# A change to a kernel

A Trainium2 kernel in Tile. Each change is traced through the code before it is run; then its result is given, and at the end why.

## The inputs

From the reference program:

~~~python
D_MODEL = 2048
BATCH = 1
SEQ = 256
DEPTH = 1
PLE_DIM = 256
R_HEADS = 16
R_HEAD = 64
R_WIDTH = R_HEADS * R_HEAD
DECAY_LORA = 64
AAA_LORA = 64
GATE_LORA = 160
R_GN_EPS = 64e-5
RWKV_COLS = 3 * R_WIDTH + DECAY_LORA + AAA_LORA + GATE_LORA
M_HEADS = 8
M_QK = 64
M_V = 128
M_WIDTH = M_HEADS * M_V
CONV_K = 4
CHUNK = 128
M_NORM_EPS = 1e-6
MLSTM_COLS = 2 * M_HEADS * M_QK + 2 * M_WIDTH + 2 * M_HEADS
GATE_COLS = 2 * D_MODEL
IN_COLS = RWKV_COLS + MLSTM_COLS + GATE_COLS
N_GROUPS = 4
EXPERTS_PER_GROUP = 8
N_EXPERTS = N_GROUPS * EXPERTS_PER_GROUP
TOP_K = 2
D_EXPERT = 512
MOE_BLOCK = 128
LN_EPS = 1e-5
ALPHA = (2 * DEPTH) ** 0.25
BETA = (8 * DEPTH) ** -0.25
kernel_name = 'hybrid_rwkv7_mlstm_hmoe_block'
F32 = jnp.float32
~~~

The reference program's inputs, by name, type and shape:

~~~text
x: float32 [1, 256, 2048]
p: float32 [1, 1, 256, 256]
w_in: float32 [1, 2048, 10544]
mu_shift: float32 [1, 3360]
w0: float32 [1, 1024]
w_w2: float32 [1, 64, 1024]
a0: float32 [1, 1024]
w_a2: float32 [1, 64, 1024]
w_g2: float32 [1, 160, 1024]
k_k: float32 [1, 1024]
k_a: float32 [1, 1024]
r_k: float32 [1, 16, 64]
lnx_w: float32 [1, 1024]
lnx_b: float32 [1, 1024]
conv_w: float32 [1, 4, 1024]
conv_b: float32 [1, 1024]
i_bias: float32 [1, 8]
f_bias: float32 [1, 8]
mh_w: float32 [1, 1024]
b_gate: float32 [1, 4096]
w_br: float32 [1, 1024, 2048]
w_bm: float32 [1, 1024, 2048]
w_out: float32 [1, 2048, 2048]
ln1_w: float32 [1, 2048]
ln1_b: float32 [1, 2048]
w_rg: float32 [1, 2048, 4]
b_rg: float32 [1, 4]
w_re: float32 [1, 2048, 32]
b_re: float32 [1, 32]
w_gate: float32 [1, 32, 2048, 512]
w_up: float32 [1, 32, 2048, 512]
w_down: float32 [1, 32, 512, 2048]
w_pg: float32 [1, 2048, 2048]
w_ple: float32 [1, 256, 2048]
ln2_w: float32 [1, 2048]
ln2_b: float32 [1, 2048]
~~~

## The kernel

This version passes the check below. Parts that the changes do not touch are left out, as marked.

~~~python
import math
from contextlib import ExitStack
import numpy as np
import concourse.bass as bass
import concourse.tile as tile
from concourse import mybir
from concourse._compat import with_exitstack
FT = mybir.dt.float32
FR = mybir.dt.float32r
I32 = mybir.dt.int32
AF = mybir.ActivationFunctionType
OP = mybir.AluOpType
AX = mybir.AxisListType
ENG = mybir.EngineType
D = 2048
T = 256
NE = 32
ALPHA = 2.0 ** 0.25
CDEC = math.exp(-0.5)
_VEC = {}
_n = 0
for _name, _w in (("mu_r", 8), ("mu_k", 8), ("mu_v", 8), ("mu_l", 3), ("w0", 8), ("a0", 8), ("k_k", 8),
# ... lines 23 to 26 left out
NVEC = _n
_CST = {}
# ... lines 29 to 34 left out
NCST = _n
# ... lines 36 to 39 left out
    def put(name, a):
        c[:, _CST[name]:_CST[name] + a.shape[1]] = a
# ... lines 42 to 59 left out
def _selectors():
    s = np.zeros((8, 8, 128), np.float32)
    for h in range(8):
        s[h, h, :] = 1.0
    return s.reshape(8, 1024)
PG_AT = (-1, 1, 4, 8, 10, 12, 14, 16, 18, 20)
NPG = 206
AHEAD = 4
PLE_K = (6, 8, 8, 8)
LN2_POOL = (1, 3, 5, 7)
HOOK_GU, HOOK_LN, HOOK_IT = (-10, -5, 1, 7), 12, 17
Y_M1, Y_TG = (0, 1), (0, 1)
Y_PRO = (1, 1, 1, 2, 1, 1, 2, 2, 1, 1, 1, 1, 1, 2, 1, 2)
def _carve(t, off, *dims, p0=0, p1=128):
    n = int(np.prod(dims))
    ap = t[p0:p1, off:off + n]
    if len(dims) > 1:
        names = "abcde"[:len(dims)]
        ap = ap.rearrange("p (%s) -> p %s" % (" ".join(names), " ".join(names)),
                          **{m: d for m, d in zip(names, dims)})
    return ap
@with_exitstack
def hybrid_block(ctx: ExitStack, tc: tile.TileContext, xt, xp, vec, cst, sel8, rows, ln1c, pt, w_lora, w_rkv, w_qk,
# ... lines 83 to 85 left out
    pe, act, dve, pool, sp = nc.tensor, nc.scalar, nc.vector, nc.gpsimd, nc.sync
    mm = pe.matmul
    sb = ctx.enter_context(tc.tile_pool(name="sb", bufs=1))
    ps = ctx.enter_context(tc.tile_pool(name="ps", bufs=1, space=bass.MemoryType.PSUM))
    ctx.enter_context(tc.manual_schedule())
    def dump(name, ap):
        if dbg is not None and name in dbg:
            sp.dma_start(dbg[name], ap)
    def bank2():
        return ps.tile([128, 2, 512], FT, name="dps", tag="d", bufs=2)
    def bank():
        return ps.tile([128, 512], FT, name="mps", tag="m", bufs=4)
    def big(i, dt=FT):
        return sb.tile([128, 4096], dt, name=f"B{i}", tag=f"B{i}")
    B = [big(i, FR if i in (2, 7, 8, 9) else FT) for i in range(12)]
    M = sb.tile([128, 1024], FT, name="M")
    C = sb.tile([128, NCST], FT, name="C")
    V = sb.tile([128, NVEC], FT, name="V")
    V1 = sb.tile([128, 35], FT, name="V1")
    sm = sb.tile([128, 160], FT, name="sm")
    def passing(dt=FT):
        return sb.tile([128, 1280], dt, name="R", tag="R")
    R0 = passing()
    def cst_(name, w=None, o=0):
        return C[:, _CST[name] + o:_CST[name] + o + (w or 128)]
    def v_(name, i):
        return V[:, _VEC[name] + i:_VEC[name] + i + 1]
    ident = cst_("ident")
# ... lines 114 to 136 left out
    def unit(kind, srcs, nk, ncol, mv, evac):
        u = len(units)
        units.append((kind, nk, ncol, mv, evac))
        for k in range(0, nk, 2):
            loads.append([s[:, k:k + 2, :] for s in srcs])
            subs.extend([(u, k, len(loads) - 1), (u, k + 1, len(loads) - 1)])
    def issue(n):
        while state["dma"] < min(n, len(loads)):
            i = state["dma"]
            o = 0
            for s in loads[i]:
                w = s.shape[-1]
                sp.dma_start(wraw[i % 4][:, :, o:o + w], s)
                o += w
            state["dma"] += 1
            if i in between:
                between[i]()
    def split(n):
        while state["split"] < min(n, len(subs)):
            i = state["split"]
            u, k, d = subs[i]
            ncol = units[u][2]
            src, h = wraw[d % 4][:, k % 2, :ncol], wh[i % 4][:, :ncol]
            act.activation(h, src, AF.Copy)
            dve.tensor_tensor(wl[i % 4][:, :ncol], src, h.bitcast(FT), op=OP.subtract)
            if k % 2 == 1:
                issue(d + 5)
            state["split"] += 1
    mixers, evacs = [], []
    clock = {"wait": 0}
    def empty(n=1, every=False):
        while n and evacs:
            try:
                next(evacs[0])
                n -= 1
            except StopIteration:
                evacs.pop(0)
        assert n or not evacs or not every
# ... lines 175 to 190 left out
    def drain():
        empty(100, True)
        while mixers:
            try:
                next(mixers[0])
            except StopIteration:
                mixers.pop(0)
# ... lines 198 to 245 left out
    Q = _carve(F1, 1548, 2, 256)
    Kp = _carve(F1, 2060, 2, 256)
    PR = _carve(K1, 0, 2, 2, 2, 128)
# ... lines 249 to 252 left out
    QK = _carve(K1, 3072, 2, 256)
# ... lines 254 to 257 left out
    BA = _carve(K2, 0, 2, 4, 4, 128)
    TG = _carve(K0, 0, 2, 4, 2, 64)
# ... lines 260 to 268 left out
    def shift_mix(dst, src, mu, omu):
        act.activation(dst, src, AF.Identity, bias=0.0, scale=omu)
        dve.scalar_tensor_tensor(dst[:, 1:], src[:, :255], mu, dst[:, 1:], op0=OP.mult, op1=OP.add)
    def chunk_of(p_, c):
        return p_[:, c // 2, (c % 2) * 256:(c % 2) * 256 + 256]
    def vm(name, i):
        return v_(name, i), V1[:, _VEC[name] + i:_VEC[name] + i + 1]
    def evac_lora(p_):
        mu, omu = vm("mu_l", 0)
        shift_mix(zl, chunk_of(p_, 0), mu, omu)
        mu, omu = vm("mu_l", 1)
        shift_mix(zg0, chunk_of(p_, 1), mu, omu)
        mu, omu = vm("mu_l", 2)
        shift_mix(zg1, chunk_of(p_, 2)[:32], mu[:32], omu[:32])
        act.activation(igfg, chunk_of(p_, 2), AF.Copy)
        yield
        act.activation(zl[:64], zl[:64], AF.Tanh)
        act.activation(zg0, zg0, AF.Sigmoid)
        act.activation(zg1, zg1, AF.Sigmoid)
    def evac_rk(g):
        def f(p_):
            while free["zr"] < g - 1:
                yield
            for c in range(2):
                shift_mix(zr[:, c], chunk_of(p_, c), *vm("mu_r", 2 * g + c))
                yield
                shift_mix(zk[:, c], chunk_of(p_, 2 + c), *vm("mu_k", 2 * g + c))
                yield
            if g:
                mixers.append(rwkv(g))
        return f
    def evac_v(g):
        def f(p_):
            while free["zv"] < g - 1:
                yield
            for c in range(4):
                shift_mix(zv[:, c // 2, c % 2], chunk_of(p_, c), *vm("mu_v", 2 * g + c))
                yield
            if g == 0:
                mixers.append(rwkv(0))
        return f
    def pairs(out_, lhsT, rhs):
        for i in range(2):
            r = slice(64 * i, 64 * i + 64)
            mm(out_[r], lhsT[r], rhs[r], start=True, stop=True)
# ... lines 314 to 319 left out
        pw, pa, pg = bank(), bank(), bank()
# ... lines 321 to 346 left out
        dve.tensor_tensor(cs, cs, mid.to_broadcast([128, 4, 129]), op=OP.subtract)
# ... lines 348 to 385 left out
        for tb in range(2):
# ... lines 387 to 400 left out
        for tb in range(2):
# ... lines 402 to 456 left out
        for tb in range(2):
# ... lines 458 to 465 left out
        for tb in range(2):
# ... lines 467 to 522 left out
        py = bank()
# ... lines 524 to 535 left out
        dve.tensor_tensor(lo_, yT, hi.bitcast(FT), op=OP.subtract)
        free["y"] = g
        yield 1
    def norm(ys, tb):
        n = len(ys)
        for q, y in enumerate(ys):
            m = mean[:, tb, q::n]
            dve.tensor_reduce(m, y, axis=AX.X, op=OP.add)
            dve.tensor_scalar(m, m, -1.0 / 64, None, op0=OP.mult)
            dve.tensor_tensor(yN[:, tb, q::n], y, m[:, :, None].to_broadcast([128, 4 // n, 64]), op=OP.add)
        act.activation(ysq[:, tb], yN[:, tb], AF.Square)
        dve.tensor_reduce(rstd[:, tb], ysq[:, tb], axis=AX.X, op=OP.add)
        act.activation(rstd[:, tb], rstd[:, tb], AF.Sqrt, scale=1.0 / 64, bias=eps_r)
        dve.reciprocal(rstd[:, tb], rstd[:, tb])
        dve.tensor_tensor(yN[:, tb], yN[:, tb], rstd[:, tb, :, None].to_broadcast([128, 4, 64]), op=OP.mult)
# ... lines 551 to 568 left out
    sel = _carve(K1, 768, 8, 128, p1=8)
# ... lines 570 to 578 left out
        def f(p_):
            while free["zr"] < 3:
                yield
            for c in range(4):
                src, d, i = chunk_of(p_, c), dst[:, c], 4 * w + c
                act.activation(d, src, AF.Identity, scale=v_("cw3", i), bias=v_("conv_b", i))
                for j in range(1, 4):
                    dve.scalar_tensor_tensor(d[:, j:], src[:, :256 - j], v_("cw%d" % (3 - j), i), d[:, j:],
                                             op0=OP.mult, op1=OP.add)
                yield
            act.activation(sgq, dst, AF.Sigmoid)
            dve.scalar_tensor_tensor(dst, dst, 1.0 if w == 0 else 0.125, sgq, op0=OP.mult, op1=OP.mult)
        return f
    def evac_mv(w):
        def f(p_):
            while free["Q"] < 3:
                yield
            for tb in range(2):
                act.activation(vm_[:, tb, 4 * w:4 * w + 4, :128], p_[:, tb].rearrange("p (h n) -> p h n", h=4),
                               AF.Copy)
                yield
            if w == 0:
                pool.memset(vm_[:, :, :, 128:129], 1.0)
            else:
                mixers.append(mlstm())
        return f
    def evac_o(w):
        def f(p_):
            for b in range(2):
                act.activation(so[:, 4 * w + 2 * b:4 * w + 2 * b + 2].rearrange("p c t -> p (c t)"), p_[:, b],
                               AF.Sigmoid)
                yield
            free["o"] = w
        return f
    def mlstm():
# ... lines 614 to 619 left out
        for tb in range(2):
            pe.transpose(pc[:, tb * 128:tb * 128 + 128], igfg[:, tb * 128:tb * 128 + 128], ident)
        for tb in range(2):
# ... lines 623 to 644 left out
        for tb in range(2):
# ... lines 646 to 650 left out
        for tb in range(2):
# ... lines 652 to 657 left out
        held = {}
        def scores(h):
            c, n = h // 2, slice(64 * (h % 2), 64 * (h % 2) + 64)
            e = ew[h % 2]
            p0 = bank()
            held[h] = [p0]
            mm(p0[:, 256:], sel[:, h, :], Mrow, start=True, stop=True)
            mm(p0[:, :256], kT[n, c, :128], qT[n, c, :], start=True, stop=True)
            dve.tensor_scalar(e[:, :256], p0[:, 256:], gcol[:, 0, h:h + 1], 0.0, op0=OP.add, op1=OP.min)
            dve.tensor_scalar(e[:, 256:], p0[:, 384:], gcol[:, 1, h:h + 1], 0.0, op0=OP.add, op1=OP.min)
            act.activation(e, e, AF.Exp)
        def scores_late(h):
            c, n = h // 2, slice(64 * (h % 2), 64 * (h % 2) + 64)
            held[h].append(bank())
            mm(held[h][1][:, :128], kT[n, c, 128:], qT[n, c, 128:], start=True, stop=True)
        def finish(h):
            e = ew[h % 2]
            p0, p1 = held[h]
            ed = e.rearrange("p (a b) -> p a b", b=128)
            dve.tensor_tensor(ed[:, ::2, :], ed[:, ::2, :], cst_("tri")[:, None, :].to_broadcast([128, 2, 128]),
                              op=OP.mult)
            dve.tensor_tensor(e[:, :256], e[:, :256], p0[:, :256], op=OP.mult)
            dve.tensor_tensor(e[:, 256:], e[:, 256:], p1[:, :128], op=OP.mult)
        def values(h):
            e = ew[h % 2]
            pn = held[h][1][:, 128:386]
            mm(pn[:, :129], e[:, :128], vm_[:, 0, h, :], start=True, stop=True)
            mm(pn[:, 129:], e[:, 128:256], vm_[:, 0, h, :], start=True, stop=False)
            mm(pn[:, 129:], e[:, 256:], vm_[:, 1, h, :], start=False, stop=True)
            pn2 = pn.rearrange("p (s n) -> p s n", s=2)
            dve.scalar_tensor_tensor(den[:, :, None], pn2[:, :, 128:129], -1.0, mcol[:, :, h:h + 1], op0=OP.mult,
                                     op1=OP.max)
            dve.tensor_tensor(den[:, :, None], den[:, :, None], pn2[:, :, 128:129], op=OP.max)
            dve.reciprocal(den, den)
        def copy_out(h):
            pn2 = held.pop(h)[1][:, 128:386].rearrange("p (s n) -> p s n", s=2)
            for tb in range(2):
                act.activation(hN[:, tb, h, :], pn2[:, tb, :128], AF.Copy, scale=den[:, tb:tb + 1])
        def spread(h):
            for tb in range(2):
                dve.bn_stats(hst, hN[:, tb, h, :])
                dve.bn_aggr(hmv[:, tb, h], hst)
# ... lines 700 to 722 left out
        for h2 in range(5):
# ... lines 724 to 733 left out
            for j in range(2):
                for tb in range(2):
                    pe.transpose(py[:, j * 256 + tb * 128:j * 256 + tb * 128 + 128], hN[:, tb, 2 * h2 + j, :],
                                 ident)
            for j in range(2):
                h = 2 * h2 + j
                dve.scalar_tensor_tensor(yTm[:, j], py[:, j * 256:j * 256 + 256], v_("mh_w", h), so[:, h],
                                         op0=OP.mult, op1=OP.mult)
            hi, lo_ = ymh[:, 2 * h2:2 * h2 + 2], yml[:, 2 * h2:2 * h2 + 2]
            act.activation(hi, yTm, AF.Copy)
            dve.tensor_tensor(lo_, yTm, hi.bitcast(FT), op=OP.subtract)
            yield 1
    def evac_gate(u):
        def f(p_):
            for c in range(4):
                i = 4 * u + c
                act.activation(gates[i // 16][:, i % 16], chunk_of(p_, c), AF.Sigmoid, bias=v_("b_gate", i))
                yield
        return f
    fl = lambda a: a.rearrange("p c t -> p (c t)")
    ym, mix, xa = [], [], []
    def evac_br(u):
        def f(p_):
            for b in range(2):
                gt = fl(gates[0][:, 4 * u + 2 * b:4 * u + 2 * b + 2])
                dve.tensor_tensor(gt, gt, p_[:, b], op=OP.mult)
                yield
        return f
    def evac_bm(u):
        def f(p_):
            if u == 0:
                mix.extend(_carve(big(i, FR), 0, 16, 256) for i in (4, 5))
            for b in range(2):
                i = 4 * u + 2 * b
# ... lines 768 to 772 left out
                hi = fl(mix[0][:, i:i + 2])
                act.activation(hi, gr, AF.Copy)
                dve.tensor_tensor(fl(mix[1][:, i:i + 2]), gr, hi.bitcast(FT), op=OP.subtract)
                yield
        return f
    stats = _carve(sm, 16, 2, 4, 6)
    def evac_out(u):
        def f(p_):
            x1, xres = xa
            for tb in range(2):
                o = slice(512 * u, 512 * u + 512)
                dve.scalar_tensor_tensor(x1[:, tb, o], xres[:, tb, o], ALPHA, p_[:, tb], op0=OP.mult,
                                         op1=OP.add)
                dve.bn_stats(stats[:, tb, u], x1[:, tb, o])
                yield
        return f
    wg_ = [None] * 12
    def place(i):
        if wg_[i] is None:
            wg_[i] = big(i)
        return wg_[i]
    def expert(e):
        return 8 * (e % 4) + e // 4
    QS = (2, 1, 0, 3)
    gus = [(e, q) for e in range(NE) for q in QS]
    gu_free = [0, 1, 2, 3]
    gu_at, gu_place = {}, {}
    def load_gu(n=8):
        while n and gu_free and len(gu_at) < len(gus):
            n -= 1
            e, q = gus[len(gu_at)]
            gu_place[e, q] = gu_free.pop(0)
            w = gu_at[e, q] = place(gu_place[e, q])
            for j, src in enumerate((w_gate, w_up)):
                s = src[expert(e)].rearrange("(p k) f -> p (k f)", k=16)
                sp.dma_start(w[:, j * 2048:j * 2048 + 2048], s[:, q * 2048:q * 2048 + 2048])
    ring = []
    for e in range(NE):
        ring += [("pg", PG_AT.index(e - 1), 0)] if e - 1 in PG_AT else []
        ring += [("dn", e, 0), ("dn", e, 1)]
    loaded = [0]
    def item(*key):
        return place((10, 5, 6, 7)[ring.index(key) % 4])
    def load_items(n):
        for kind, e, q in ring[loaded[0]:loaded[0] + n]:
            w = item(kind, e, q)
            if kind == "dn":
                s = w_down[expert(e)].rearrange("(c p) n -> p c n", p=128)
                w = w.rearrange("p (c n) -> p c n", c=2)
                for c in range(2) if e == NE - 1 else (slice(0, 2),):
                    sp.dma_start(w[:, c], s[:, 2 * q:2 * q + 2][:, c])
            else:
                sp.dma_start(w[:, :18 * NPG], w_pg[e])
        loaded[0] += n
    lnr = _carve(B[11], 0, 2, 2048)
    lnc = _carve(sm, 128, 2, 16)
    def load_lnr():
        sp.dma_start(sm[:, 128:160], ln1c)
        for i in range(2):
            sp.dma_start(lnr[:, i], rows[i:i + 1, :].to_broadcast([128, 2048]))
    xm = (xh, xl)
    def u_rk(g):
        unit("T", [w_rkv[0, g], w_rkv[1, g]], 16, 512, xm, evac_rk(g))
    def u_v(g):
        unit("T", [w_rkv[2, g], w_rkv[2, g + 1]], 16, 512, xm, evac_v(g))
    def u_gt(*us):
        for u in us:
            unit("T", [w_gt[u]], 16, 512, xm, evac_gate(u))
# ... lines 841 to 855 left out
    for w in range(2):
        unit("T", [w_o[w]], 16, 512, xm, evac_o(w))
    n_in = len(units)
    for u in range(4):
        unit("T", [w_br[u]], 8, 512, (yrh, yrl), evac_br(u))
    n_br = len(units)
    for u in range(4):
        unit("T", [w_bm[u]], 8, 512, ym, evac_bm(u))
    n_bm = len(units)
    n_ld = len(loads)
    for u in range(4):
        unit("N", [w_out[u]], 16, 512, mix, evac_out(u))
# ... lines 868 to 871 left out
    for q in range(4):
        sp.dma_start(xraw[:, 4 * q:4 * q + 4], xt[:, 4 * q:4 * q + 4])
        if q < 3:
            issue(q + 1)
        if q == 0:
            sp.dma_start(V, vec)
    sp.dma_start(C, cst)
    pool.dma_start(lwt, lw[0])
    pool.dma_start(lg1t, lg1[0])
    pool.dma_start(ifbt.rearrange("p w h -> p (w h)"), ifb.to_broadcast([128, 16]))
    def vec_ready():
        pool.memset(Gf.rearrange("p a b c -> p (a b c)"), 0.0)
        dve.tensor_scalar(V1[:, :27], V[:, :27], -1.0, 1.0, op0=OP.mult, op1=OP.add)
        dve.tensor_scalar(V1[:, 27:], V[:, _VEC["k_a"]:_VEC["k_a"] + 8], -1.0, 1.0, op0=OP.mult, op1=OP.add)
    def part_x(q):
        s = slice(4 * q, 4 * q + 4)
        act.activation(xh[:, s], xraw[:, s], AF.Copy)
        dve.tensor_tensor(xl[:, s], xraw[:, s], xh[:, s].bitcast(FT), op=OP.subtract)
    part_x(0)
    at_step.update({1: lambda: part_x(1), 4: lambda: part_x(2), 8: lambda: part_x(3), 10: vec_ready})
    pool.memset(resets, 1.0)
    pool.memset(resets[:, :, 0:1], 0.0)
    pool.memset(BA.rearrange("p a b c d -> p (a b c d)"), 0.0)
    run(n_in)
    run(n_br)
    drain()
    rw = passing()
    wrt = _carve(rw, 0, 16, 36)
    brt = _carve(rw, 576, 36)
    ptT = _carve(M, 256, 2, 256)
    sp.dma_start(wrt, w_rt)
    sp.dma_start(ptT, pt)
    sp.dma_start(brt, b_rt.to_broadcast([128, 36]))
    run(n_bm)
    x1 = _carve(big(8), 0, 2, 2048)
    acc = _carve(big(9), 0, 2, 2048)
    xa.extend((x1, acc))
    for tb in range(2):
        sp.dma_start(acc[:, tb], xp[tb * 128:tb * 128 + 128, :])
    run(len(units))
    empty(100, True)
    load_items(3)
    mv = sm[:, 8:12].rearrange("p (s w) -> p s w", s=2)
    nmu = sm[:, 15:16]
    for tb in range(2):
# ... lines 917 to 919 left out
        if tb == 0:
            dve.scalar_tensor_tensor(nmu, mv[:, 0, 0:1], -1.0, mv[:, 0, 1:2], op0=OP.mult, op1=OP.mult)
    x1T = _carve(big(4), 0, 16, 256)
    plt = bank()
    for q in range(4):
        o = slice(512 * q, 512 * q + 512)
        act.activation(x1[:, 0, o], x1[:, 0, o], AF.Identity, scale=mv[:, 0, 1:2], bias=nmu)
        dve.tensor_scalar(x1[:, 1, o], x1[:, 1, o], mv[:, 1, 0:1], mv[:, 1, 1:2], op0=OP.subtract, op1=OP.mult)
    def logits(k):
        j = k % 4
        for i in range(2):
            mm(plt[32 * j:32 * j + 32, 256 * i:256 * i + 256], wrt[:, k, 4 * i:4 * i + 32], x1T[:, k, :],
               start=k < 4 and i == 0, stop=k >= 12 and i == 1)
    for q in range(4):
        for half in range(2):
            pt_ = bank()
            for j in range(2):
                k = 4 * q + 2 * half + j
                for tb in range(2):
                    pe.transpose(pt_[:, j * 256 + tb * 128:j * 256 + tb * 128 + 128],
                                 x1[:, tb, k * 128:k * 128 + 128], ident)
            for j in range(2):
                k = 4 * q + 2 * half + j
# ... lines 943 to 948 left out
        for tb in range(2):
# ... lines 950 to 960 left out
    for tb in range(2):
# ... lines 962 to 964 left out
    for tb in range(2):
        act.activation(acc[:, tb].rearrange("t (p k) -> t k p", k=16),
                       x1[:, tb].rearrange("t (k p) -> t k p", k=16), AF.Copy, scale=ALPHA)
    def ple(u, pp=None):
        n = min(NPG, D - NPG * u)
        o = slice(NPG * u, NPG * u + n)
        w, wp = (_carve(item("pg", u, 0), *a) for a in ((0, 16, NPG), (16 * NPG, 2, NPG)))
        halves = lambda b: b.rearrange("p (s n) -> p s n", s=2)[:, :, :n]
        pd = bank2() if u else None
        pp = halves(pd[:, 0] if u else pp)
        k0 = 0
        for k1 in PLE_K * (u == 0) + (16,):
            for k in range(k0, k1):
                for tb in range(2):
                    mm(pp[:, tb], x1T[:, k, tb * 128:tb * 128 + 128], w[:, k, :n], start=k == 0 and tb == 0,
                       stop=k == 15 and tb == 1)
            k0 = k1
            if k1 < 16:
                yield
        pq = halves(pd[:, 1] if u else bank())
        for tb in range(2):
            for k in range(2):
                mm(pq[:, tb], ptT[:, k, tb * 128:tb * 128 + 128], wp[:, k, :n], start=k == 0 and tb == 0,
                   stop=k == 1 and tb == 1)
        load_items(1)
        sg = _carve(passing(), 0, 2, NPG)[:, :, :n]
        act.activation(sg, pp, AF.Sigmoid)
        dve.tensor_tensor(sg, sg, pq, op=OP.mult)
        dve.tensor_tensor(acc[:, :, o], acc[:, :, o], sg, op=OP.add)
# ... lines 994 to 998 left out
    def rt(*dims):
        n = int(np.prod(dims))
        a = _carve(M, ro[0], *dims)
        ro[0] += n
        return a
# ... lines 1004 to 1006 left out
    def first_max(src, n, top, sel_):
        tmp = rt(2, n)
        t1 = rt(2, 1)
        dve.tensor_reduce(top, src, axis=AX.X, op=OP.max)
        dve.tensor_tensor(tmp, src, top.to_broadcast([128, 2, n]), op=OP.is_equal)
        dve.tensor_tensor(tmp, tmp, cst_("io32", n)[:, None, :].to_broadcast([128, 2, n]), op=OP.mult)
        dve.tensor_reduce(t1, tmp, axis=AX.X, op=OP.min)
        dve.tensor_tensor(sel_, tmp, t1.to_broadcast([128, 2, n]), op=OP.is_equal)
# ... lines 1015 to 1028 left out
    wts, rnk = (sb.tile([128, 2, 4, 8], FT, name=n) for n in ("wts", "rnk"))
# ... lines 1030 to 1046 left out
    cnt = sb.tile([1, 32], I32, name="cnt")
# ... lines 1048 to 1050 left out
    def expert_weights():
        dve.tensor_reduce(gw, eg, axis=AX.X, op=OP.add)
        dve.reciprocal(gw, gw)
        dve.tensor_scalar(w1, ee, 1.0, None, op0=OP.add)
        dve.reciprocal(w1, w1)
        dve.tensor_tensor(w1, w1, gw, op=OP.mult)
        dve.tensor_tensor(w2, w1, ee, op=OP.mult)
        dve.tensor_tensor(s1, s1, w1.to_broadcast([128, 2, 8]), op=OP.mult)
        dve.tensor_tensor(s2, s2, w2.to_broadcast([128, 2, 8]), op=OP.mult)
        dve.tensor_tensor(wt12, s1, s2, op=OP.add)
        dve.tensor_tensor(wts, tall(wt12), wide(gsel), op=OP.mult)
    xg = _carve(B[11], 0, 16, 128)
    yq = _carve(B[11], 2048, 2048)
    OH = _carve(M, 0, 2, 128)
    hb = _carve(M, 768, 128)
# ... lines 1066 to 1068 left out
    xgo = [_carve(C, _CST[n], 16, 32) for n in ("eye64", "tris")]
    hbo = [_carve(sm, 32, 128), _carve(V, 0, 128)]
    def gather(oh, dst, n):
        for k0 in range(0, 16, 4):
            pf = bank().rearrange("p (k s) -> p k s", k=4)[:, :, :n]
            for k in range(4):
                kc = k0 + k
                for tb in range(2):
                    mm(pf[:, k, :], x1[:, tb, kc * 128:kc * 128 + 128], oh[:, tb, :], start=tb == 0, stop=tb == 1)
            act.activation(dst[:, k0:k0 + 4, :], pf, AF.Copy)
    def hot_quad(e0):
        dve.tensor_tensor(OH.rearrange("p s (e n) -> p s e n", e=4),
                          rnk[:, :, :, e0 // 4, None].to_broadcast([128, 2, 4, 32]),
                          cst_("io32", 32)[:, None, None, :].to_broadcast([128, 2, 4, 32]), op=OP.is_equal)
    def gather_quad(e0, lo=0):
        gather(OH[:, :, lo:], xg[:, :, lo:], 128 - lo)
        dve.tensor_tensor(OH.rearrange("p s (e n) -> p s e n", e=4), OH.rearrange("p s (e n) -> p s e n", e=4),
                          wts[:, :, :, e0 // 4, None].to_broadcast([128, 2, 4, 32]), op=OP.mult)
    def up_part(e, q, xs, pu):
        w = _carve(gu_at[e, q], 0, 2, 4, 512)
        for k in range(4):
            for j in range(4):
                mm(pu[32 * j:32 * j + 32].rearrange("p (a f) -> p a f", a=2), xs[:, 4 * q + k, :],
                   w[:, :, k, 128 * j:128 * j + 128], start=q == QS[0] and k == 0,
                   stop=q == QS[-1] and k == 3)
    def glu(pu, dst):
        act.activation(dst, pu[:, :128], AF.Sigmoid)
        dve.tensor_tensor(dst, dst, pu[:, :128], op=OP.mult)
        dve.tensor_tensor(dst, dst, pu[:, 128:256], op=OP.mult)
    def turn_h(h):
        ph = bank()
        pe.transpose(ph[:, :128], h, ident)
        act.activation(h, ph[:, :128], AF.Copy)
        return h
    def down(e, hT_, pd=None, cs=range(4)):
        pd = bank() if pd is None else pd
        for c in cs:
            w = _carve(item("dn", e, c // 2), 0, 2, 2048)
            for j in range(4):
                mm(pd[32 * j:32 * j + 32, :], hT_[:, 32 * c:32 * c + 32], w[:, c % 2, 512 * j:512 * j + 512],
                   start=c == 0, stop=c == 3)
        return pd
    def weights(sw, swt):
        pw = bank()
        for tb in range(2):
            pe.transpose(pw[:, tb * 128:tb * 128 + 128], sw[:, tb, :], ident)
        act.activation(swt, pw[:, :256], AF.Copy)
        return pw
    def scatter():
        SWT = _carve(passing(), 0, 256)
        weights(OH, SWT)
        yield
        for j in range(4):
            pt_, o = bank2(), slice(512 * j, 512 * j + 512)
            for tb in range(2):
                mm(pt_[:, tb, :], SWT[:, tb * 128:tb * 128 + 128], yq[:, o], start=True, stop=True)
            dve.tensor_tensor(acc[:, :, o], acc[:, :, o], pt_, op=OP.add)
    def hot(dst, e, base, n, ranks=None):
        ranks = rnk[:, :, e % 4, e // 4] if ranks is None else ranks
        dve.tensor_scalar(rsh, ranks, float(-base), None, op0=OP.add)
        for tb in range(2):
            dve.tensor_scalar(dst[:, tb, :].rearrange("p (j n) -> p j n", j=n),
                              cst_("io32", 32)[:, None, :].to_broadcast([128, n, 32]), rsh[:, tb:tb + 1], None,
                              op0=OP.is_equal)
    def pick(oh, src=None, yo=None):
        src = x1 if src is None else src
        yo = _carve(passing(), 0, 512) if yo is None else yo
        pz = bank()
        for tb in range(2):
            for j in range(4):
                mm(pz[32 * j:32 * j + 32, :], oh[:, tb, :], src[:, tb, 512 * j:512 * j + 512], start=tb == 0,
                   stop=tb == 1)
        act.activation(yo, pz, AF.Copy)
        return yo
    def turn(yo, dst):
        pz = bank()
        for i in range(4):
            pe.transpose(pz[:, 128 * i:128 * i + 128], yo[:, 128 * i:128 * i + 128], ident)
        act.activation(dst.rearrange("p (j i) s -> p i j s", i=4),
                       pz.rearrange("p (i j s) -> p i j s", i=4, s=32), AF.Copy)
    def gather_over(e, base, dst):
        hot(OHo, e, base, 1)
        turn(pick(OHo), dst)
    def weights_over(e, base, r):
        oh = _carve(r, 512, 2, 128)
        hot(oh, e, base, 4)
        oh = oh.bitcast(FT)
        pw = weights(oh, _carve(r, 1024, 256))
        for tb in range(2):
            mm(pw[:, 256:257], oh[:, tb, :], wts[:, tb, e % 4, e // 4:e // 4 + 1], start=tb == 0, stop=tb == 1)
        dve.tensor_copy(wsl, pw[:, 256:257])
    def scatter_over(pd, r, zs):
        yh, yl, oht = _carve(r, 0, 512), _carve(r, 512, 512), _carve(r, 1024, 256)
        act.activation(yh, pd, AF.Copy, scale=wsl)
        dve.scalar_tensor_tensor(yl, pd, wsl, yh.bitcast(FT), op0=OP.mult, op1=OP.subtract)
        for tb in range(2):
            pz = [bank() if z is None else z for z in zs[4 * tb:4 * tb + 4]]
            for y in (yh, yl):
                for j, z in enumerate(pz):
                    q = slice(32 * j, 32 * j + 32)
                    mm(z, oht[q, tb * 128:tb * 128 + 128], y[q], start=y is yh, stop=y is yl)
            for j, z in enumerate(pz):
                o = slice(512 * j, 512 * j + 512)
                dve.tensor_tensor(acc[:, tb, o], acc[:, tb, o], z, op=OP.add)
    def block_over(e, base, h):
        r = passing(FR)
        pd = down(e, turn_h(h))
        weights_over(e, base, r)
        scatter_over(pd, r, [None] * 8)
    def rest(e, c0, base):
        if base < T:
            with tc.If(c0 > base):
                gather_over(e, base, xgo[0])
                pu = bank()
                for q in QS:
                    up_part(e, q, xgo[0], pu[:, :256])
                glu(pu, hbo[0])
                block_over(e, base, hbo[0])
                rest(e, c0, base + 32)
    def count(e):
        return nc.values_load(cnt[0:1, expert(e):expert(e) + 1], min_val=0, max_val=256,
                              skip_runtime_bounds_check_because="a count of 256 tokens")
    lr = _carve(yq, 0, 512)
    lsel = _carve(yq, 512, 4, 128)
    lsel4 = _carve(yq, 1024, 128)
    same = _carve(yq, 1152, 128)
    full, wrow, idx = V1[:, 1:3], V1[:, 3:4], V1[:, 4:5].bitcast(I32)
    mvj, dj, sj, mrow, rrow, stj = V1[:, 5:7], V1[:, 7:8], V1[:, 8:9], V1[:, 9:10], V1[:, 10:11], V1[:, 11:17]
    def last_ready():
        for i in range(2):
            n = slice(32 * i, 32 * i + 4)
            sp.dma_start(lr[n], rows[2 + i:3 + i, :].rearrange("o (j n) -> (o j) n", j=4))
            dve.tensor_copy(lsel[n], ident[n, n, None].to_broadcast([4, 4, 128]))
            dve.tensor_copy(lsel4[n].rearrange("p (j n) -> p j n", j=4), ident[n, n, None].to_broadcast([4, 4, 32]))
        dve.tensor_copy(same.rearrange("p (j n) -> p j n", j=4),
                        cst_("eye32", 32)[:, None, :].to_broadcast([128, 4, 32]))
        own = rnk[:, :, (NE - 1) % 4, (NE - 1) // 4]
        dve.tensor_scalar(full, cst_("tok", 2), cnt_l, None, op0=OP.add)
        dve.scalar_tensor_tensor(full, own, -2.0, full, op0=OP.mult, op1=OP.add)
        dve.scalar_tensor_tensor(full, own, 0.0, full, op0=OP.is_ge, op1=OP.mult)
        dve.tensor_tensor(full, full, own, op=OP.add)
    def spread_rows(ln2, lj):
        for i in range(2):
            n = slice(32 * i, 32 * i + 4)
            for j in range(4):
                pz = bank()
                mm(pz, lsel[n, j, :], lr[n], start=True, stop=True)
                act.activation(ln2[:, i, 512 * j:512 * j + 512], pz, AF.Copy)
            pz = bank()
            mm(pz, lsel4[n], lr[n], start=True, stop=True)
            act.activation(lj[:, i], pz, AF.Copy)
    def norm_all(ln2, ob):
        for tb in range(2):
            for u in range(4):
                dve.bn_stats(stats[:, tb, u], acc[:, tb, 512 * u:512 * u + 512])
            dve.bn_aggr(mv[:, tb], stats[:, tb])
            act.activation(mv[:, tb, 1:2], mv[:, tb, 1:2], AF.Sqrt, bias=eps_l)
            dve.reciprocal(mv[:, tb, 1:2], mv[:, tb, 1:2])
            for u in range(4):
                o = slice(512 * u, 512 * u + 512)
                a, z = acc[:, tb, o], ob[:, tb, o]
                dve.scalar_tensor_tensor(z, a, mv[:, tb, 0:1], ln2[:, 0, o], op0=OP.subtract, op1=OP.mult)
                if 4 * tb + u in LN2_POOL:
                    act.activation(z, z, AF.Copy, scale=mv[:, tb, 1:2])
                    pool.tensor_tensor(z, z, ln2[:, 1, o], op=OP.add)
                else:
                    dve.scalar_tensor_tensor(z, z, mv[:, tb, 1:2], ln2[:, 1, o], op0=OP.mult, op1=OP.add)
            sp.dma_start(out[tb * 128:tb * 128 + 128, :], ob[:, tb])
    def rows_ready(base, w):
        oh = _carve(w, 1536, 2, 128)
        hot(oh, NE - 1, base, 4, full)
        pick(oh[:, :, :32], acc, _carve(w, 1024, 512))
        pw = bank()
        for tb in range(2):
            mm(pw[:, :1], oh[:, tb, :], wts[:, tb, (NE - 1) % 4, (NE - 1) // 4, None], start=tb == 0, stop=tb == 1)
        for tb in range(2):
            mm(pw[:, 1:2], oh[:, tb, :], cst_("row4", 1, tb), start=tb == 0, stop=tb == 1)
        dve.tensor_copy(wrow, pw[:, :1])
        dve.tensor_tensor(idx, pw[:, 1:2], cst_("tile", 1), op=OP.add)
    def rows_out(pd, w):
        lj, a, z = _carve(w, 0, 2, 512), _carve(w, 1024, 512), _carve(w, 1792, 512)
        dve.scalar_tensor_tensor(z, pd, wrow, a, op0=OP.mult, op1=OP.add)
        dve.bn_stats(stj, z)
        dve.bn_aggr(mvj, stj)
        pz = bank()
        mm(pz[:, :1], same, mvj[:, :1], start=True, stop=True)
        dve.scalar_tensor_tensor(dj, pz[:, :1], -0.25, mvj[:, :1], op0=OP.mult, op1=OP.add)
        dve.scalar_tensor_tensor(sj, dj, dj, mvj[:, 1:2], op0=OP.mult, op1=OP.add)
        mm(pz[:, 1:2], same, sj, start=True, stop=True)
        dve.tensor_scalar(mrow, pz[:, :1], 0.25, None, op0=OP.mult)
        act.activation(rrow, pz[:, 1:2], AF.Sqrt, scale=0.25, bias=eps_l)
        dve.scalar_tensor_tensor(z, z, mrow, lj[:, 0], op0=OP.subtract, op1=OP.mult)
        dve.reciprocal(rrow, rrow)
        dve.scalar_tensor_tensor(z, z, rrow, lj[:, 1], op0=OP.mult, op1=OP.add)
        pool.indirect_dma_start(out=out.rearrange("t (j n) -> (t j) n", j=4),
                                out_offset=bass.IndirectOffsetOnAxis(ap=idx, axis=0), in_=z, in_offset=None)
    hot_quad(0)
    yo = pick(OH[:, :, :32])
    c0 = count(0)
    next(ple0)
    turn(yo, xg[:, :, :32])
    next(ple0)
    expert_weights()
    with tc.If(c0 > 32):
        gather_over(0, 32, xgo[0])
        with tc.If(c0 > 64):
            gather_over(0, 64, xgo[1])
    for e in range(NE - 1):
        i = e % 4
        with tc.If(c0 > 96):
            rest(e, c0, 96)
            gather_over(e, 32, xgo[0])
            gather_over(e, 64, xgo[1])
        if e < NE - 2:
            hot(OHo, e + 1, 32, 1)
        if e:
            pu, pu2 = bank2(), bank2()
        pus = [pu[:, 0, :256], pu[:, 1, :256], pu2[:, 0, :256]]
        for q in QS:
            up_part(e, q, xg[:, :, 32 * i:32 * i + 32], pus[0])
            with tc.If(c0 > 32):
                up_part(e, q, xgo[0], pus[1])
                with tc.If(c0 > 64):
                    up_part(e, q, xgo[1], pus[2])
            gu_free.append(gu_place[e, q])
            load_gu()
        if e == NE - 2:
            load_items(2)
        glu(pus[0], hb)
        if e == 0:
            list(ple0)
            gather_quad(0, 32)
        with tc.If(c0 > 32):
            glu(pus[1], hbo[0])
            with tc.If(c0 > 64):
                glu(pus[2], hbo[1])
        c1 = count(e + 1)
        if e < NE - 2:
            with tc.If(c1 > 32):
                turn(pick(OHo), xgo[0])
                with tc.If(c1 > 64):
                    gather_over(e + 1, 64, xgo[1])
        pd = down(e, turn_h(hb))
        if e >= NE - 4:
            r = passing(FR)
            weights_over(e, 0, r)
            scatter_over(pd, r, [None] * 8)
        for j in range(4 if e < NE - 4 else 0):
            src, dst = pd[32 * j:32 * j + 32, :], yq[32 * i:32 * i + 32, 512 * j:512 * j + 512]
            act.activation(dst, src, AF.Copy)
        r = passing(FR)
        with tc.If(c0 > 32):
            turn_h(hbo[0])
            weights_over(e, 32, r)
            with tc.If(c0 > 64):
                down(e, turn_h(hbo[1]), pu[:, 0])
            down(e, hbo[0], pu2[:, 1])
        if e < NE - 3:
            load_items(2)
        with tc.If(c0 > 32):
            scatter_over(pu2[:, 1], r, [pu[:, 1], pu2[:, 0], None, None, None, None, pu2[:, 1], pu[:, 1]])
            with tc.If(c0 > 64):
                weights_over(e, 64, r)
                scatter_over(pu[:, 0], r, [None] * 8)
        c0 = c1
        if i == 3:
            sc = scatter()
            next(sc)
            hot_quad(e + 1)
            gather_quad(e + 1)
            list(sc)
        if e == NE - 4:
            last_ready()
        if e in PG_AT:
            list(ple(PG_AT.index(e)))
            if e == PG_AT[-1]:
                gu_free.append(4)
                load_gu()
    e = NE - 1
    ln2 = _carve(place(gu_free.pop()), 0, 2, 2048)
    wl_, ob = big((10, 5, 6, 7)[len(ring) % 4]), _carve(big((10, 5, 6, 7)[(len(ring) + 1) % 4]), 0, 2, 2048)
    spread_rows(ln2, _carve(wl_, 0, 2, 512))
    rows_ready(0, wl_)
    norm_all(ln2, ob)
    pu, pd = bank(), bank()
    for q in QS:
        up_part(e, q, xg[:, :, 96:], pu[:, :256])
    glu(pu, hb)
    act.activation(sm[:, 15:16], one_c, AF.Sqrt)
    down(e, turn_h(hb), pd)
    rows_out(pd, wl_)
    def rest_last(base):
        if base < T:
            with tc.If(c0 > base):
                gather_over(e, base, xgo[0])
                pu = bank()
                for q in QS:
                    up_part(e, q, xgo[0], pu[:, :256])
                glu(pu, hbo[0])
                rows_ready(base, wl_)
                rows_out(down(e, turn_h(hbo[0])), wl_)
                rest_last(base + 32)
    rest_last(32)
def _layout(i):
    f = lambda n: np.asarray(i[n])[0]
    A = np.ascontiguousarray
    perm = (16 * np.arange(128)[None, :] + np.arange(16)[:, None]).reshape(-1)
    kp = lambda w, n: A(w.reshape(n, 128, w.shape[1]).transpose(1, 0, 2))
    tiles = lambda w, c: A(np.stack([kp(w[:, o:o + c], w.shape[0] // 128) for o in range(0, w.shape[1], c)]))
    x, p, w_in = np.asarray(i["x"])[0], f("p"), f("w_in")
    a = {}
    a["xt"] = kp(x.T, 16)
    a["xp"] = A(x[:, perm])
    cols = {"mu_l": np.zeros(384, np.float32)}
    mu = f("mu_shift")
    cols["mu_r"], cols["mu_k"], cols["mu_v"] = mu[:1024], mu[1024:2048], mu[2048:3072]
    cols["mu_l"][:288] = mu[3072:]
    for n in ("w0", "a0", "k_k", "k_a", "lnx_w", "lnx_b", "conv_b", "mh_w", "b_gate"):
        cols[n] = f(n)
    cols["r_k"] = f("r_k").reshape(-1)
    for j in range(4):
        cols["cw%d" % j] = f("conv_w")[j]
    vec = np.zeros((128, NVEC), np.float32)
    for n, v in cols.items():
        vec[:, _VEC[n]:_VEC[n] + v.size // 128] = v.reshape(-1, 128).T
    a["vec"] = vec
    a["cst"] = _constants()
    a["sel8"] = _selectors()
    a["ln1c"] = A(np.concatenate([f("ln1_w").reshape(128, 16), f("ln1_b").reshape(128, 16)], 1))
    a["rows"] = A(np.stack([f("ln1_w")[perm], f("ln1_b")[perm], f("ln2_w"), f("ln2_b")]))
    a["pt"] = kp(p.T, 2)
    lora = np.zeros((D, 384), np.float32)
    lora[:, :288] = w_in[:, 3072:3360]
    lora[:, 288:296] = w_in[:, 5408:5416]
    lora[:, 320:328] = w_in[:, 5416:5424]
    a["w_lora"] = kp(lora, 16)
    a["w_rkv"] = A(tiles(w_in[:, :3072], 256).reshape(3, 4, 128, 16, 256))
    a["w_qk"] = tiles(w_in[:, 3360:4384], 512)
    a["w_mv"] = tiles(w_in[:, 4384:5408], 512)
    a["w_o"] = tiles(w_in[:, 5424:6448], 512)
    a["w_gt"] = tiles(w_in[:, 6448:], 512)
    low = np.concatenate([np.concatenate([f("w_w2"), f("w_a2")], 0).reshape(128, 4, 256),
                          f("w_g2")[:128].reshape(128, 4, 256)], 2)
    a["lw"] = A(low.transpose(1, 0, 2))
    a["lg1"] = A(f("w_g2")[128:].reshape(32, 4, 256).transpose(1, 0, 2))
    a["w_br"] = tiles(f("w_br"), 512)
    a["w_bm"] = tiles(f("w_bm"), 512)
    a["w_out"] = tiles(f("w_out")[:, perm], 512)
    a["ifb"] = A(np.concatenate([f("i_bias"), f("f_bias")])[None])
    a["w_rt"] = A(np.concatenate([f("w_rg"), f("w_re")], 1).reshape(128, 16, 36))
    a["b_rt"] = A(np.concatenate([f("b_rg"), f("b_re")])[None])
    for n in ("w_gate", "w_up", "w_down"):
        a[n] = A(f(n))
    n = -(-D // NPG)
    wpg, wpl = np.zeros((128, 16, n * NPG), np.float32), np.zeros((128, 2, n * NPG), np.float32)
    wpg[:, :, :D], wpl[:, :, :D] = f("w_pg").reshape(128, 16, D), kp(f("w_ple"), 2)
    cut = lambda w, m: w.reshape(128, m, n, NPG).transpose(2, 0, 1, 3).reshape(n, 128, m * NPG)
    a["w_pg"] = A(np.concatenate([cut(wpg, 16), cut(wpl, 2)], 2))
    return a
_INS = ["xt", "xp", "vec", "cst", "sel8", "rows", "ln1c", "pt", "w_lora", "w_rkv", "w_qk", "w_mv", "w_o", "w_gt", "lw",
        "lg1", "w_br", "w_bm", "w_out", "ifb", "w_rt", "b_rt", "w_gate", "w_up", "w_down", "w_pg"]
_OUTS = [((256, 2048), "float32")]
def kernel(**inputs):
# ... lines 1432 to 1435 left out
    from concourse.bass_utils import run_bass_kernel_spmd as _run
    nc = _bacc.Bacc("TRN2", target_bir_lowering=False, num_devices=1)
    laid = _layout(inputs)
    arrays, args = {}, []
    for name in _INS:
        a = laid[name]
        arrays[f"in_{name}_dram"] = a
        args.append(nc.dram_tensor(f"in_{name}_dram", a.shape, _mybir.dt.from_np(a.dtype), kind="ExternalInput").ap())
    for i, (shape, dtype) in enumerate(_OUTS):
        dt = _mybir.dt.from_np(_np.dtype(dtype))
        args.append(nc.dram_tensor(f"out_{i}_dram", shape, dt, kind="ExternalOutput").ap())
    with _tile.TileContext(nc) as tc:
        hybrid_block(tc, *args)
    r = _run(nc, [arrays], core_ids=[0])
    got = tuple(r.results[0][f"out_{i}_dram"] for i in range(len(_OUTS)))
    return got[0].reshape(1, 256, 2048)
~~~

## The check

Each version is built for the chip and then run in the instruction-level simulator with its race detector on. The run must end, and the outputs must be finite and agree with the reference within bounds. A version can fail by a data race, a semaphore race, a deadlock, NaN or inf, wrong values, a read of memory that it has not written, or a refusal by the build. The simulator fills memory that was never written with NaN and refuses most reads of bytes that still belong to an earlier tile. Tile gives a tile its slot at its first write; tiles of one tag take their slots in the order in which the code first writes them, while other ready work may be reordered; a deadlock over slots is found when the kernel is built. The race detector takes semaphore waits and drains, with what follows from them, as order. Queue order serves between TensorE's matmuls and transposes, except in the row-tile case below; on another engine it does not order a compute instruction's write after an earlier compute instruction's read, whatever the distance. It also counts as data races, when nothing orders them, two engines on one PSUM bank and 32-partition quadrant, reads included; two matmuls from different row tiles of one tiling mode into one bank and quadrant; and two Pool instructions in which different Q7 cores both read or both write the same 16 partitions, the cores being counted from each operand's start partition. A wait on an engine's compute instruction covers its earlier compute instructions. Most reads of SBUF or PSUM bytes last written under another tensor's name are refused, padding included.

## Change 1, to the kernel above

~~~diff
--- before.py
+++ after.py
@@ -810,8 +810,10 @@
     for e in range(NE):
         ring += [("pg", PG_AT.index(e - 1), 0)] if e - 1 in PG_AT else []
         ring += [("dn", e, 0), ("dn", e, 1)]
-    loaded = [0]
+    loaded, last_place = [0], []
     def item(*key):
+        if key == ("dn", NE - 1, 1):
+            return place(last_place[0])
         return place((10, 5, 6, 7)[ring.index(key) % 4])
     def load_items(n):
         for kind, e, q in ring[loaded[0]:loaded[0] + n]:
@@ -1189,17 +1191,15 @@
         return nc.values_load(cnt[0:1, expert(e):expert(e) + 1], min_val=0, max_val=256,
                               skip_runtime_bounds_check_because="a count of 256 tokens")
     lr = _carve(yq, 0, 512)
-    lsel = _carve(yq, 512, 4, 128)
-    lsel4 = _carve(yq, 1024, 128)
-    same = _carve(yq, 1152, 128)
+    lj = _carve(yq, 512, 2, 512)
+    same = _carve(yq, 1536, 128)
+    oh_l = _carve(yq, 1664, 2, 128)
     full, wrow, idx = V1[:, 1:3], V1[:, 3:4], V1[:, 4:5].bitcast(I32)
     mvj, dj, sj, mrow, rrow, stj = V1[:, 5:7], V1[:, 7:8], V1[:, 8:9], V1[:, 9:10], V1[:, 10:11], V1[:, 11:17]
     def last_ready():
-        for i in range(2):
-            n = slice(32 * i, 32 * i + 4)
-            sp.dma_start(lr[n], rows[2 + i:3 + i, :].rearrange("o (j n) -> (o j) n", j=4))
-            dve.tensor_copy(lsel[n], ident[n, n, None].to_broadcast([4, 4, 128]))
-            dve.tensor_copy(lsel4[n].rearrange("p (j n) -> p j n", j=4), ident[n, n, None].to_broadcast([4, 4, 32]))
+        pool.memset(lr, 0.0)
+        for j in range(4):
+            sp.dma_start(lr[32 * j:32 * j + 2], rows[2:4, 512 * j:512 * j + 512])
         dve.tensor_copy(same.rearrange("p (j n) -> p j n", j=4),
                         cst_("eye32", 32)[:, None, :].to_broadcast([128, 4, 32]))
         own = rnk[:, :, (NE - 1) % 4, (NE - 1) // 4]
@@ -1207,16 +1207,22 @@
         dve.scalar_tensor_tensor(full, own, -2.0, full, op0=OP.mult, op1=OP.add)
         dve.scalar_tensor_tensor(full, own, 0.0, full, op0=OP.is_ge, op1=OP.mult)
         dve.tensor_tensor(full, full, own, op=OP.add)
-    def spread_rows(ln2, lj):
-        for i in range(2):
-            n = slice(32 * i, 32 * i + 4)
-            for j in range(4):
+    def spread_rows(ln2):
+        r = passing(FR)
+        rh, rl, sel = _carve(r, 0, 512), _carve(r, 512, 512), _carve(r, 1024, 2, 128)
+        act.activation(rh, lr, AF.Copy)
+        dve.tensor_tensor(rl, lr, rh.bitcast(FT), op=OP.subtract)
+        dve.tensor_copy(sel, cst_("eye32", 2)[:, :, None].to_broadcast([128, 2, 128]))
+        yield
+        for j in range(4):
+            n = slice(32 * j, 32 * j + 2)
+            for i in range(2):
                 pz = bank()
-                mm(pz, lsel[n, j, :], lr[n], start=True, stop=True)
+                mm(pz, sel[n, i, :], rh[n], start=True, stop=False)
+                mm(pz, sel[n, i, :], rl[n], start=False, stop=True)
                 act.activation(ln2[:, i, 512 * j:512 * j + 512], pz, AF.Copy)
-            pz = bank()
-            mm(pz, lsel4[n], lr[n], start=True, stop=True)
-            act.activation(lj[:, i], pz, AF.Copy)
+                dve.tensor_copy(lj[32 * j:32 * j + 32, i], pz[32 * j:32 * j + 32])
+            yield
     def norm_all(ln2, ob):
         for tb in range(2):
             for u in range(4):
@@ -1234,20 +1240,19 @@
                 else:
                     dve.scalar_tensor_tensor(z, z, mv[:, tb, 1:2], ln2[:, 1, o], op0=OP.mult, op1=OP.add)
             sp.dma_start(out[tb * 128:tb * 128 + 128, :], ob[:, tb])
-    def rows_ready(base, w):
-        oh = _carve(w, 1536, 2, 128)
-        hot(oh, NE - 1, base, 4, full)
-        pick(oh[:, :, :32], acc, _carve(w, 1024, 512))
+    def rows_ready(base):
+        hot(oh_l, NE - 1, base, 4, full)
+        pick(oh_l[:, :, :32], acc, lr)
         pw = bank()
         for tb in range(2):
-            mm(pw[:, :1], oh[:, tb, :], wts[:, tb, (NE - 1) % 4, (NE - 1) // 4, None], start=tb == 0, stop=tb == 1)
-        for tb in range(2):
-            mm(pw[:, 1:2], oh[:, tb, :], cst_("row4", 1, tb), start=tb == 0, stop=tb == 1)
+            mm(pw[:, :1], oh_l[:, tb, :], wts[:, tb, (NE - 1) % 4, (NE - 1) // 4, None], start=tb == 0, stop=tb == 1)
+        for tb in range(2):
+            mm(pw[:, 1:2], oh_l[:, tb, :], cst_("row4", 1, tb), start=tb == 0, stop=tb == 1)
         dve.tensor_copy(wrow, pw[:, :1])
         dve.tensor_tensor(idx, pw[:, 1:2], cst_("tile", 1), op=OP.add)
-    def rows_out(pd, w):
-        lj, a, z = _carve(w, 0, 2, 512), _carve(w, 1024, 512), _carve(w, 1792, 512)
-        dve.scalar_tensor_tensor(z, pd, wrow, a, op0=OP.mult, op1=OP.add)
+    def rows_out(pd):
+        z = _carve(passing(), 0, 512)
+        dve.scalar_tensor_tensor(z, pd, wrow, lr, op0=OP.mult, op1=OP.add)
         dve.bn_stats(stj, z)
         dve.bn_aggr(mvj, stj)
         pz = bank()
@@ -1292,7 +1297,10 @@
                     up_part(e, q, xgo[1], pus[2])
             gu_free.append(gu_place[e, q])
             load_gu()
+            if e == NE - 2:
+                next(sr)
         if e == NE - 2:
+            last_place.append(gu_free.pop())
             load_items(2)
         glu(pus[0], hb)
         if e == 0:
@@ -1339,16 +1347,18 @@
             list(sc)
         if e == NE - 4:
             last_ready()
+        if e == NE - 3:
+            ln2 = _carve(place((10, 5, 6, 7)[(len(ring) - 1) % 4]), 0, 2, 2048)
+            sr = spread_rows(ln2)
+            next(sr)
         if e in PG_AT:
             list(ple(PG_AT.index(e)))
             if e == PG_AT[-1]:
                 gu_free.append(4)
                 load_gu()
     e = NE - 1
-    ln2 = _carve(place(gu_free.pop()), 0, 2, 2048)
-    wl_, ob = big((10, 5, 6, 7)[len(ring) % 4]), _carve(big((10, 5, 6, 7)[(len(ring) + 1) % 4]), 0, 2, 2048)
-    spread_rows(ln2, _carve(wl_, 0, 2, 512))
-    rows_ready(0, wl_)
+    ob = _carve(item("dn", NE - 2, 0), 0, 2, 2048)
+    rows_ready(0)
     norm_all(ln2, ob)
     pu, pd = bank(), bank()
     for q in QS:
@@ -1356,7 +1366,7 @@
     glu(pu, hb)
     act.activation(sm[:, 15:16], one_c, AF.Sqrt)
     down(e, turn_h(hb), pd)
-    rows_out(pd, wl_)
+    rows_out(pd)
     def rest_last(base):
         if base < T:
             with tc.If(c0 > base):
@@ -1365,8 +1375,8 @@
                 for q in QS:
                     up_part(e, q, xgo[0], pu[:, :256])
                 glu(pu, hbo[0])
-                rows_ready(base, wl_)
-                rows_out(down(e, turn_h(hbo[0])), wl_)
+                rows_ready(base)
+                rows_out(down(e, turn_h(hbo[0])))
                 rest_last(base + 32)
     rest_last(32)
 def _layout(i):
~~~

### Trace

**Step 1. Hunks in order.**
1. `item`: key `("dn", 31, 1)` now resolves to `place(last_place[0])`.
2. `lj` and `oh_l` move into `yq` (B11) at columns 512 and 1664, and `same` moves within it from column 1152 to 1536.
3. `last_ready`: a Pool memset of `lr`, then four DMAs of two rows each to partitions 32j.
4. `spread_rows` becomes a generator with a tile from `passing(FR)` (tag R); its matmuls have K=2 and are split into high and low parts.
5. `rows_ready` and `rows_out` use `oh_l`, `lr`, `lj` and a `passing()` tile.
6. Expert loop: `next(sr)` in the q loop at e = 30, `last_place.append(gu_free.pop())`, and `ln2` with the first `next(sr)` at the end of e = 29.
7. Tail: `ob` is `item("dn", 30, 0)`, and the calls drop `w`.

**Step 2. Ring places.** The ring has 64 `dn` entries plus 10 `pg` entries, 74 in all. `dn` 29 sits at 68 and 69 (B10, B5), `dn` 30 at 70 and 71 (B6, B7), and `dn` 31 at 72 and 73. Index 72 gives B10; index 73 would have given B5. `ln2` takes `(10,5,6,7)[73 % 4]`, which is B5. Its last reader is `down(29, ...)`, traced before the end of e = 29. B5 is therefore free of later weight reads, since `dn` 31 half 1 goes elsewhere.

**Step 3. Is `gu_free` non-empty at the pop?** Five places circulate after `gu_free.append(4)`, and there are 128 quarters. After e = 30, 124 are consumed and 4 are outstanding, so one place is free. That place was last read by `up_part` of e = 30, traced before `load_items(2)`, so the DMA's write follows those reads through Tile's dependencies. The pop precedes the first lookup of key `("dn", 31, 1)`. This one holds.

**Step 4. B11 extents and first writers.** `lr` is 0..512, `lj` 512..1536, `same` 1536..1664 and `oh_l` 1664..1920, within 2048. `scatter()` at e = 27 is the last reader of `yq` data: at e = 28 the copy loop has `range(4 if e < NE - 4 else 0)`, which is empty. `pool.memset(lr, 0.0)` covers all 128 partitions before `act.activation(rh, lr, AF.Copy)`, so no unwritten bytes enter the split. `lj` is written for all four quadrants, both i, before `rows_out`.

**Step 5. Is the PSUM sharing in `spread_rows` a conflict?** ACT reads all of `pz` while `dve.tensor_copy(lj[...], pz[32*j:...])` reads one quadrant of it. Both touch one tensor, and Tile orders any two engines on one bank within a tensor. Row tiles 32j change between banks: each (j, i) has its own `bank()`, and its two matmuls share a row tile. A slot passes on only after its readers. No conflict here.

**Step 6. How many steps does the generator take?** `next(sr)` at e = 29 writes `rh`, `rl` and `sel` and stops at the first `yield`. The four calls in the q loop of e = 30 run j = 0, 1, 2, 3, each stopping at its own `yield`, so no StopIteration arises. The tile `r` is 1280 columns wide: 512 + 512 + 256 fits exactly. Its lifetime therefore runs from the end of e = 29 to the last q of e = 30.

**Step 7. Does any other R tile get its first write inside that lifetime?** `sb` has `bufs=1`, and every `passing()` carries `tag="R"`: one slot.
- End of e = 29, after `next(sr)`: `e in PG_AT` is false (the largest entry is 20), so no `ple`.
- Start of e = 30: the body opens with `with tc.If(c0 > 96): rest(e, c0, 96)`, then `gather_over(e, 32, xgo[0])` and `gather_over(e, 64, xgo[1])`.

`gather_over` is `turn(pick(OHo), dst)`. `pick` with `yo=None` takes `_carve(passing(), 0, 512)` and writes it by `act.activation(yo, pz, AF.Copy)`. `rest` also reaches `block_over`, with `r = passing(FR)`. All of this stands in the code before the q loop with its `next(sr)` calls.

**Step 8. Can that write get the slot?** The new tile's first write at the top of e = 30 needs the slot of `spread_rows`' tile to be released. The release depends on all accessors of that tile, and among them are `mm(pz, sel[n, i, :], rh[n], ...)` and the `rl` matmul for j = 0..3, issued in the q loop after the If. Those come later in the same TensorE stream than the If's own matmuls and transposes: `turn` transposes `yo`, so TensorE must get past the ACT write first. The matmuls cannot move ahead of the If either, because they are traced after it, the kernel runs under `tc.manual_schedule()`, and an If is scheduled as a unit that outside instructions do not interleave with. Hence the copy into `yo` waits for matmuls that stand behind the If.

**Step 9. Does the condition save it?** The If is traced whatever `c0` is at run time, so slots are assigned inside it at build. A small count of tokens does not remove the wait.

**Step 10. Does the earlier code avoid such overlaps?** Elsewhere each R tile is finished before the next one is written. At i = 3, `scatter` holds `SWT` across `hot_quad` and `gather_quad`, and `gather` takes no R tile. In the e loop, `r = passing(FR)` for `weights_over(e, 32, r)` is held across `down` and `load_items`, which take none. The new generator's tile is the only one held across an iteration boundary.

**Step 11. Remaining places.** `ob` on B6 holds `dn` 30 half 0, whose last `down` is traced before `norm_all`. `rows_out`'s `z = _carve(passing(), 0, 512)` comes after `r` is finished. In `rows_ready`, `pick(..., acc, lr)` overwrites `lr` after the split has read it. The contents of `eye32` lie in `_constants`, partly left out; columns 0 and 1 are assumed to select rows 32j and 32j + 1.

**Step 12. Weighing.** One fault was found, and it holds on every schedule: the single R slot is held from the end of e = 29 to the q loop of e = 30, while the If at the top of e = 30 first-writes further R tiles. The forecast is a slot deadlock, found when the kernel is built.

Verdict before the run: it deadlocks (chance of passing: 5 in 100).

### Result

The version deadlocked.

~~~text
DeadlockException: Deadlock detected!
Tile R_47101 (needed by I-47096, BassTileConditionalBlock from kernel.py::1283) is waiting for a slot of tag 'R' (without tag= or offset=, a tile's tag is its name) of pool 'sb' (bufs=1); all of that tag's slots are held by R_47092.
If the tiles on a line above must be live at the same time, raise bufs= for their tag or give some of them another tag.
  line 1457, in kernel: with _tile.TileContext(nc) as tc:
~~~

## Trying a fix

Steps 7 and 8 found this: R_47092 is the tile of `spread_rows`, holding the one slot (bufs=1) since the end of e = 29, and R_47101 is a tile that the conditional block I-47096, likely the `tc.If(c0 > 96)` opening e = 30, needs before the q loop can free it.

~~~diff
--- before.py
+++ after.py
@@ -1287,4 +1287,6 @@
         if e < NE - 2:
             hot(OHo, e + 1, 32, 1)
+        else:
+            next(sr)
         if e:
             pu, pu2 = bank2(), bank2()
@@ -1351,5 +1353,4 @@
             ln2 = _carve(place((10, 5, 6, 7)[(len(ring) - 1) % 4]), 0, 2, 2048)
             sr = spread_rows(ln2)
-            next(sr)
         if e in PG_AT:
             list(ple(PG_AT.index(e)))
~~~

The generator's R tile is now first written after the opening If of e = 30 and last read in the same q loop, whose If holds only `up_part`; the next `passing(FR)` follows it. The `else` is reached only at e = 30, and five `next` calls meet five yields. No space is added. What remains is a fault hidden by the deadlock, in the K=2 matmuls, the copies into `lj` or the moved weight places. Chance of passing: 83 in 100.

The patched version passed the check.

The run confirms that starting the generator behind the opening If of e = 30 removes the deadlock, and that no second fault stops this version in the check; the patched version was not run on a chip. The patch cures the fault: the two R tiles no longer need to be live together. It gives up preparing `rh`, `rl` and `sel` before that If. The split and its four steps in the q loop stay.

## Why change 1 failed

The rule that decides the case is that a tile gives up its slot only after all its accessors, so tiles of one tag that must be live at the same time may not outnumber `bufs`. It comes from `bufs=1` in the code together with the message's own remedy, and it applies to the If whatever `c0` is at run time. Before the change `spread_rows` took no R tile: it read `lsel`, `lsel4` and `lr` in `yq`, and ran whole after the expert loop.

On a chip. The build stops while the instructions are being ordered, so no program exists and nothing reaches a chip.

The trace in hindsight. Steps 7 and 8 decided it, and step 9 rightly set the run-time condition aside. Step 8 leaned partly on what `tc.manual_schedule()` does, which no printed line shows; the message confirms the wait.

Step 11 assumed the columns of `eye32`, whose contents lie in the left-out part of `_constants`. The patched version keeps the split, the shared `pz` reads, the `gu_free.pop()` and B5 for `ln2`, and it passed, so for the simulator the assumption of step 11 is borne out.

To carry over. When a change keeps a tile live across other code, as a generator stepped through a loop does, list every first write of the same tag between the tile's first write and its last use, conditional blocks included, and compare the number of tiles that must be live together with `bufs`.
